# A change to a kernel

A Trainium2 kernel in Tile. Each change is traced through the code before it is run; then its result is given, and at the end why.

## The inputs

From the reference program:

~~~python
D_MODEL = 2048
BATCH = 1
SEQ = 256
DEPTH = 2
N_A = DEPTH // 2
N_B = DEPTH - N_A
N_HEADS = 16
HEAD_DIM = D_MODEL // N_HEADS
CONV_WIDTH = 3
D_FF = 4 * D_MODEL
BLOCK_Q = 128
NORM_EPS = 1e-6
kernel_name = "yoco_shortconv_stickbreaking_sandwich"
_drawn_inputs = setup_inputs
def setup_inputs(seed: int = 0) -> dict:
    key = jax.random.key(seed)
    ks = jax.random.split(key, 16)
    D = D_MODEL
    f32 = jnp.float32
    def nrm(k, shape, fan_in):
        return jax.random.normal(k, shape, f32) * (fan_in ** -0.5)
    def gain(k, shape):
        return 1.0 + 0.02 * jax.random.normal(k, shape, f32)
    return {
        "x": jax.random.normal(ks[0], (BATCH, SEQ, D), f32),
        "a_w_in": nrm(ks[1], (N_A, D, 3 * D), D),
        "a_conv_w": nrm(ks[2], (N_A, CONV_WIDTH, D), CONV_WIDTH),
        "a_w_out": nrm(ks[3], (N_A, D, D), D),
        "kv_norm_g": gain(ks[4], (D,)),
        "w_kv": nrm(ks[5], (D, 2 * D), D),
        "b_w_q": nrm(ks[6], (N_B, D, D), D),
        "b_w_o": nrm(ks[7], (N_B, D, D), D),
        "mix_pre_g": gain(ks[8], (DEPTH, D)),
        "mix_post_g": gain(ks[9], (DEPTH, D)),
        "mlp_pre_g": gain(ks[10], (DEPTH, D)),
        "mlp_post_g": gain(ks[11], (DEPTH, D)),
        "mlp_w_up": nrm(ks[12], (DEPTH, D, D_FF), D),
        "mlp_w_down": nrm(ks[13], (DEPTH, D_FF, D), D_FF),
    }
def setup_inputs(seed=0):
    import zlib
    import numpy as np
    out = dict(_drawn_inputs(seed))
    spreads = {}
    factors = {'kv_norm_g': 17.354, 'mix_post_g': 2.961, 'mlp_pre_g': 3.238, 'mlp_post_g': 3.686}
    for name, (base, spread) in spreads.items():
        noise = np.random.default_rng([zlib.crc32(name.encode()), seed]).standard_normal(out[name].shape)
        drawn = base * np.exp(spread * noise) if base else spread * noise
        out[name] = __import__('jax').numpy.asarray(drawn.astype(out[name].dtype))
    for name, factor in factors.items():
        out[name] = (out[name] * factor).astype(out[name].dtype)
    return out
~~~

## The kernel

This version passes the check below. Parts that the changes do not touch are left out, as marked.

~~~python
import numpy as np
import concourse.bass as bass
import concourse.tile as tile
from concourse import mybir
from concourse._compat import with_exitstack
F32 = mybir.dt.float32
F32R = mybir.dt.float32r
AF = mybir.ActivationFunctionType
ALU = mybir.AluOpType
P = 128
D = 2048
T = 256
NB = T // P
# ... lines 14 to 17 left out
LEAD = 6
CH = 8
CW = CH * P
HALF = CW // 2
EDGE = 4
# ... lines 23 to 31 stand in the diff
G_MIX0, G_KV, G_MIX1, G_C0, G_C1, G_C2, G_MLP0, G_MLP1 = range(8)
NG = 8
B_POST0, B_MPOST0, B_POST1, B_MPOST1 = range(4)
class Buf:
    def __init__(self, cls, shape, dt, name, bank=None):
        self.cls, self.shape, self.dt, self.name, self.bank = cls, shape, dt, name, bank
        self.slot = self.tile = self.home = None
        self.writes, self.reads, self.users, self.owner = [], [], [], None
    def col(self, a=0, b=None):
        b = self.shape[1] if b is None else b
        return View(self, [(a, b)], lambda t: t[:, a:b])
    def view(self, spans, ap):
        return View(self, spans, ap)
class View:
    def __init__(self, buf, spans, ap):
        self.buf, self.spans, self.ap = buf, spans, ap
    def w(self):
        return self.ap(self.buf.tile)
    def r(self):
        t = self.ap(self.buf.tile)
        return t.bitcast(F32) if self.buf.dt == F32R else t
    def as3(self, pattern, **sizes):
        return View(self.buf, self.spans, lambda t: self.ap(t).rearrange(pattern, **sizes))
    def bc(self, n):
        return View(self.buf, self.spans, lambda t: self.ap(t).unsqueeze(1).to_broadcast([P, n, self.spans[0][1] - self.spans[0][0]]))
    def on(self, f):
        return View(self.buf, self.spans, lambda t: f(self.ap(t)))
# ... lines 59 to 65 stand in the diff
    def __init__(self, slots):
        self.slots = slots
        self.tasks = []
        self.clock = 0.0
        self.banks = [None] * 8
        self.fifo = {c: [] for c in slots}
# ... lines 72 to 77 stand in the diff
        t.start = t.end = None
        for v in reads:
            b = v.buf
# ... lines 81 to 83 left out
            if not b.home:
                b.reads += [(p, q, t) for p, q in v.spans]
            b.users.append(t)
        for b in own:
# ... lines 88 to 93 stand in the diff
                for p, q in v.spans:
                    for a, z, w in b.writes + b.reads:
                        if a < q and p < z:
                            t.preds.add(w)
            for p, q in v.spans:
                b.writes = [e for e in b.writes if not (p <= e[0] and e[1] <= q)]
                b.reads = [e for e in b.reads if not (p <= e[0] and e[1] <= q)]
                b.writes.append((p, q, t))
# ... lines 102 to 111 stand in the diff
        return t
    def _own(self, b, t):
        b.owner = t
        t.allocs.append(b)
        if b.bank is not None:
            old = self.banks[b.bank]
            if old is not None:
                t.preds.update(old.users)
            self.banks[b.bank] = b
        elif b.cls is not None:
            self.fifo[b.cls].append(b)
    def place(self):
        tasks, sem = self.tasks, self.SEM
        for t in reversed(tasks):
            d = t.ideal if t.eng == "PE" and not t.side else (t.due if t.due is not None else t.ideal + 25.0)
# ... lines 127 to 133 stand in the diff
        for t in tasks:
            for b in t.allocs:
                live[b] = len(set(b.users))
        turn = {c: 0 for c in self.slots}
        ready = {e: [] for e in ("PE", "DVE", "ACT", "SP", "POOL")}
# ... lines 139 to 149 left out
        table = None
        def slot_time(t):
# ... lines 152 to 158 left out
            at = 0.0
            for c, n in need.items():
                if len(free[c]) < n:
# ... lines 162 to 167 stand in the diff
                if e == "PE":
                    cands = [t for t in lst if t.side]
                    if nxt < len(main) and main[nxt].left == 0:
# ... lines 171 to 221 left out
            for x in t.succs:
                x.left -= 1
                lat = sem if x.eng != e or t.kb else 0.0
                if x.eng == "PE" and x.side:
# ... lines 226 to 239 stand in the diff
                if not live[b] and b.bank is None and b.cls is not None:
                    free[b.cls].append((last_use[b] + sem, b.slot))
# ... lines 242 to 255 left out
def seven(stage, i, q, j):
    if stage == "up":
        return UP_SEVEN if (q, j) != (0, 0) else ()
# ... lines 259 to 266 stand in the diff
    nc = tc.nc
    ctx.enter_context(tc.manual_schedule(engines=None))
    const = ctx.enter_context(tc.tile_pool(name="const", bufs=1))
    pages = ctx.enter_context(tc.tile_pool(name="pages", bufs=1))
    psum = ctx.enter_context(tc.tile_pool(name="ps", bufs=1, space=bass.MemoryType.PSUM))
    plan = Plan(SLOTS)
    def home(shape, dt, name):
        b = Buf(None, shape, dt, name)
        b.home = True
        b.tile = const.tile(shape, dt, name=name)
        return b
    def page(cls, shape, dt, name):
        return Buf(cls, shape, dt, name)
    def bank(i, name):
        return Buf("ps", [P, 512], F32, name, bank=i)
# ... lines 282 to 284 left out
    ones = home([P, P], F32, "ones")
    later = home([P, P], F32, "later")
    causal = home([P, P], F32, "causal")
# ... lines 288 to 293 stand in the diff
    used = [0]
    def g(i, k):
        return gv.view([(i * KD + k, i * KD + k + 1)], lambda t: t[:, i, k : k + 1])
# ... lines 297 to 300 left out
    def sub(v, a, b):
        lo = v.spans[0][0]
        return v.buf.col(lo + a, lo + b)
# ... lines 304 to 311 left out
    def act(out_, in_, func, scale=1.0, bias=0.0, accum=None, **kw):
# ... lines 313 to 322 left out
    def tt(out_, a, b, op, **kw):
        return plan.task(
            "DVE", dve(width(out_)), lambda: nc.vector.tensor_tensor(out_.w(), a.r(), b.r(), op=op),
            [a, b], [out_], **kw
        )
    def stt(out_, a, s, b, op0, op1, **kw):
        return plan.task(
            "DVE", dve(width(out_)) + 0.06,
            lambda: nc.vector.scalar_tensor_tensor(out_.w(), a.r(), val(s), b.r(), op0=op0, op1=op1),
            vs(a, s, b), [out_], **kw
        )
    def ts(out_, a, s0, s1, op0, op1=None, **kw):
        def fn():
            more = {"op1": op1} if op1 is not None else {}
            nc.vector.tensor_scalar(out_.w(), a.r(), val(s0), val(s1), op0=op0, **more)
        return plan.task("DVE", dve(width(out_), False), fn, vs(a, s0, s1), [out_], **kw)
# ... lines 339 to 342 left out
    def load(out_, src, **kw):
        return plan.task("SP", 0.06, lambda: nc.sync.dma_start(out_.w(), src), [], [out_], kb=width(out_) * 0.5, **kw)
    def load_add(out_, src, **kw):
        return plan.task(
            "POOL", 1.2, lambda: nc.gpsimd.dma_start(out_.w(), src, accum_op=ALU.add), [out_], [out_],
            kb=width(out_), **kw
        )
    def store(dst, v, **kw):
        return plan.task("SP", 0.06, lambda: nc.sync.dma_start(dst, v.r()), [v], [], kb=width(v) * 0.5, **kw)
    def mm(out_, lhsT, rhs, dur, start=True, stop=True, side=False, skip=False, **kw):
        return plan.task(
            "PE", dur,
# ... lines 355 to 368 stand in the diff
    once("DVE", 0.1, lambda: nc.vector.memset(eps.tile[:], EPS), [eps.col()])
    once("DVE", 0.2, lambda: nc.vector.memset(mean.tile[:], 1.0 / D), [mean.col()])
# ... lines 371 to 382 left out
    def lower(lo, raw, hi, gain=None):
# ... lines 384 to 387 left out
    def raw_page(name):
        return page("raw", [P, CW], F32, name)
    def split(raw, name, a=0, b=CW, parts=1, gains=None):
        hi, lo = page("hi", [P, CW], F32R, "h" + name), page("lo", [P, CW], F32R, "l" + name)
        n = (b - a) // parts
        for j in range(parts):
            c = (a + j * n, a + (j + 1) * n)
            gain = gains[j] if gains else None
            act(hi.col(*c), raw.col(*c), AF.Copy, scale=1.0 if gain is None else gain)
            lower(lo.col(*c), raw.col(*c), hi.col(*c), gain)
        return hi, lo
    def chunk(w, c, name, parts=1, gains=None):
        raw = raw_page("r" + name)
# ... lines 401 to 403 left out
        return split(raw, name, parts=parts, gains=gains)
# ... lines 405 to 408 left out
    def blk(X, k, i, b):
        o = at4(k % 4, i, b)
        return X[k // 4].view([(o, o + P)], lambda t: t[:, k % 4, i, b, :])
    def both(X, k, i):
        o = at4(k % 4, i)
        return X[k // 4].view([(o, o + NB * P)], lambda t: t[:, k % 4, i, :, :])
# ... lines 415 to 454 stand in the diff
                nc.tensor.matmul(
                    ps.w(), a.w(), w.w(), start=first and j == 0, stop=last and j == 2, skip_group_check=skip
                )
        plan.task("PE", PROD, fn, [xh, xl, hi, lo] + ([] if first else [ps]), [ps])
    class Group:
        def __init__(self, name, w, base, n, X, banks, evict, ks=1, gains=None, XS=None, sevens=(), seeds=None, qbanks=None, start=None):
# ... lines 461 to 464 left out
        def acc(self, b, c):
            if (b, c) not in self.ps:
                self.ps[b, c] = bank(self.banks[b][c], f"acc{b}{c}")
                if self.seeds is not None:
                    act(self.ps[b, c].col(), self.seeds[b][c], AF.Copy)
                    self.begun.add((b, c))
            return self.ps[b, c]
# ... lines 472 to 481 left out
        def half(self, b, c, i, last):
            hi, lo = self.parts(i)
            ps = self.acc(b, c)
            for k in range(self.ks):
                a = (k if self.ks == 2 else c) * HALF
                kk = i * self.ks + k
                product(
                    ps.col(), blk(self.X, kk, 0, b), blk(self.X, kk, 1, b), hi.col(a, a + HALF), lo.col(a, a + HALF),
                    self.first((b, c)), last and k == self.ks - 1, self.seeds is not None or bool(self.sevens),
                )
        def unit(self, b, i, last=False):
            for c in range(len(self.banks[b])):
# ... lines 494 to 517 stand in the diff
            def s(f):
                return form(self.XS, j, 0, f), form(self.XS, j, 1, f)
            def q(i):
                if i not in self.qs:
                    self.qs[i] = bank(self.qbanks[i], f"q{i}")
                return self.qs[i].col()
            def prod(ps, key, xs, part, half):
                hi, lo = part
                c = slice(half * HALF, (half + 1) * HALF)
# ... lines 527 to 541 stand in the diff
            lastseven = [j for j in order if j in self.sevens][-1]
            for b in range(NB):
# ... lines 544 to 570 left out
        def finish(self, b, c):
            self.evict(b, c, self.ps.pop((b, c)).col())
# ... lines 573 to 602 left out
    def run(groups, enter=False, leave=False):
# ... lines 604 to 612 left out
        for gr, i in units[first:last]:
            if i == 0 and gr.start is not None:
                gr.start()
            for b in range(NB):
                gr.unit(b, i, i == gr.n - 1)
            if i == gr.n - 1:
                for b, c in gr.order_out():
# ... lines 620 to 630 stand in the diff
        def __init__(self, name, post, src, dst, gain=None, tbanks=(0, 1), sevens=(), last=False, then=None):
            self.name, self.src, self.dst, self.gain, self.tbanks, self.sevens, self.last = name, src, dst, gain, tbanks, sevens, last
            self.post_row, self.turn, self.then = post, 0, then
            self.ss = [small(4) for _ in range(NB)]
            self.bias = [small() for _ in range(NB)]
            self.r = [small() for _ in range(NB)]
# ... lines 637 to 654 stand in the diff
            if scale is None:
                tt(mg.col(), ps, gp, ALU.mult, soon=1.0)
# ... lines 657 to 665 left out
        def finish(self, b):
# ... lines 667 to 669 left out
            for c in range(4):
                h = self.cols(self.h[b], c)
                stt(h, self.mg[b][c].col(), r, h, ALU.mult, ALU.add, soon=2.0 + c)
                if self.last:
                    store(rows512(self.dst, b, c), h, soon=3.0 + c)
# ... lines 675 to 712 stand in the diff
            r = self.hs[b]
            if self.gain is None:
                act(r, sub(s, 0, 1), AF.Sqrt, bias=eps.col(), scale=1.0 / D)
# ... lines 716 to 719 left out
    def convolution():
        rot = {"i": -1}
# ... lines 722 to 738 stand in the diff
        w = ws["in"]
        def load_x(q):
# ... lines 741 to 765 left out
        def enter(k):
            xp, gain = xpair[k // 2].col(k % 2 * T, (k % 2 + 1) * T).as3("p (b t) -> p b t", b=NB), g(G_MIX0, k)
# ... lines 768 to 778 left out
        def statistics():
            tt(acc.col(0, T), acc.col(0, T), acc.col(T, 2 * T), ALU.add)
            ps = bank(LEAD - 1, "ms")
            mm(ps.col(0, T), mean.col(), acc.col(0, T), 0.44)
            act(rstd, ps.col(0, T), AF.Sqrt, bias=eps.col())
            recip(rstd)
# ... lines 785 to 791 stand in the diff
            v = vring()
            tt(sub(v, 2, T + 2), sx, rstd2, ALU.mult)
            c = convs()
# ... lines 795 to 801 left out
            src = sb.as3("p (b t) -> p b t", b=NB)
# ... lines 803 to 806 left out
        pss = [next_bank("lead") for _ in range(LEAD)]
# ... lines 808 to 818 left out
        for i in range(LEAD // 3, KD):
            new = []
# ... lines 821 to 832 left out
    y = convolution()
    SETS = ([[0, 1], [2, 3]], [[4, 5], [6, 7]])
# ... lines 835 to 841 stand in the diff
        return SETS[s], qset(1 - s)
# ... lines 843 to 849 stand in the diff
                    n = 2 * j + c
                    if add is None:
                        st = page("c2", [P, 512], F32, "relu")
                        act(st.col(), ps, AF.Relu, soon=1.5)
                        st = st.col()
                    else:
# ... lines 856 to 862 stand in the diff
                    else:
                        act(r.col(), tr.col(), AF.Relu, soon=4.0)
# ... lines 865 to 867 left out
                    src = r.col().as3("p (k t) -> p k t", k=4)
                    act(piece(hid, n, 0, b), src, AF.Copy, soon=9.0)
                    tt(piece(hid, n, 1, b), src, piece(hid, n, 0, b), ALU.subtract, soon=10.0)
                    raws[b] = r
# ... lines 872 to 878 stand in the diff
                gr = Group(
                    f"u{i}{q}{j}", ws[f"up{i}{q}"], j * KD, KD, before.X, banks, up_evict(j, banks),
                    XS=before.XS, sevens=seven("up", i, q, j), qbanks=qb,
                )
                run([gr], enter=(q, j) == (0, 0))
            def down_evict(j):
                def evict(b, c, ps, add=None, op=None):
# ... lines 886 to 890 left out
                    to = part[j][b][c].col()
# ... lines 892 to 898 left out
            for j in range(2):
                banks, qb = next_set()
                seeds = None if q == 0 else [[part[j][b][c].col() for c in range(2)] for b in range(NB)]
                gr = Group(
                    f"d{i}{q}{j}", ws[f"dn{i}{q}"], j * KD, KD, hid, banks, down_evict(j),
                    XS=hidS, sevens=seven("dn", i, q, j), seeds=seeds, qbanks=qb,
# ... lines 905 to 911 stand in the diff
    def sublayer(norms, j):
        return lambda b, c, ps: norms.post(b, 2 * j + c, ps)
    mix0 = Norms("mix0", B_POST0, x, hs, gain=G_MLP0, sevens=UP_SEVEN)
    kv = Norms("kv", B_MPOST0, hs, hs)
    mix1 = Norms("mix1", B_POST1, hs, hs, gain=G_MLP1, sevens=UP_SEVEN)
    end = Norms("end", B_MPOST1, hs, out, last=True)
    def two_groups(name, w, X, norms):
        grs = []
# ... lines 920 to 926 stand in the diff
    run(outs, leave=True)
    mlp(0, mix0, kv)
    W3 = T + P
# ... lines 930 to 933 left out
    def abank(name):
        kind = "z" if name == "z" else "other"
        rot[kind] += 1
        return bank((4 if kind == "z" else 6) + rot[kind] % 2, name)
    A = {}
    chain = [None]
    def tabled(t):
        if chain[0] is not None and chain[0] not in t.preds:
            t.preds.add(chain[0])
            chain[0].succs.append(t)
        chain[0] = t
# ... lines 945 to 967 stand in the diff
            [(lo, lo + P), (lo + 2 * P, lo + 3 * P)],
            lambda t: t[:, lo : lo + W3].rearrange("p (a b) -> p a b", b=P)[:, 0:3:2, :],
        )
    cc = causal.view([(0, P)], lambda t: t[:].unsqueeze(1).to_broadcast([P, 2, P]))
    def scores(hd):
        z = bank(4 + hd % 2, "z")
        def fn():
            nc.tensor.matmul(z.tile[:, :T], kview(hd, 0, P).w(), qview(hd, 0, T).w(), start=True, stop=True)
# ... lines 976 to 999 stand in the diff
        def fn():
            nc.tensor.matmul(ex.tile[:], later_r.tile[:], first.w(), start=True, stop=False)
            nc.tensor.matmul(
                ex.tile[:].rearrange("p (a t) -> p a t", a=2)[:, :, P:], ones_r.tile[:],
                second.w().rearrange("p (a t) -> p a t", a=2), start=False, stop=True,
            )
# ... lines 1006 to 1018 stand in the diff
            nc.tensor.matmul(ot.tile[:, P:T], vv[1].w(), sub(a, T, W3).w(), start=False, stop=True)
        plan.task("PE", 0.68, fn, [a] + vv, [ot.col(0, T)], side=True)
# ... lines 1021 to 1041 stand in the diff
                then()
        return evict
    def slots(j):
# ... lines 1045 to 1047 left out
        for p in (a, b):
# ... lines 1049 to 1054 left out
            if p and p - 1 < NH // 4:
                for hd in pair(p - 1):
                    mixed(hd)
# ... lines 1058 to 1063 stand in the diff
    def values(j):
        banks = [[0, 1], [2, 3]] if j else [[4, 5], [6, 7]]
        return Group(f"v{j}", ws[f"v{j}"], 0, KD, kv.X, banks, lambda b, c, ps: keep_v(b, 2 * j + c, ps), gains=k_gains(G_KV, 1))
    groups = [values(0)]
    for j in range(4):
        for i, (kind, scale) in enumerate((("k", lambda b: kv.hs[b]), ("q", lambda b: rq[b]))):
            n = 2 * j + i
            banks = [[(2 * n + b) % 4] for b in range(NB)]
# ... lines 1072 to 1076 left out
    groups[1].start = to_attention
    groups.append(values(1))
# ... lines 1079 to 1088 stand in the diff
    mlp(1, mix1, end)
    plan.settle()
    plan.place()
    table = [None]
# ... lines 1093 to 1110 left out
    ks, ns = zip(*order)
# ... lines 1112 to 1115 left out
def banded(w, cols=CW, sevens=None):
# ... lines 1117 to 1120 left out
    for gi, pairs in enumerate(sevens or ()):
# ... lines 1122 to 1127 left out
def kernel(**inputs):
# ... lines 1129 to 1141 left out
    rows = [a["mix_post_g"][0], a["mlp_post_g"][0], a["mix_post_g"][1], a["mlp_post_g"][1]]
# ... lines 1143 to 1160 left out
    ap = {
        k: nc.dram_tensor(k, v.shape, _mybir.dt.from_np(v.dtype), kind="ExternalInput").ap()
        for k, v in arrays.items()
    }
    hs = nc.dram_tensor("hs", (T, D), _mybir.dt.float32, kind="Internal").ap()
# ... lines 1166 to 1172 left out
~~~

## The check

Each version is built for the chip and then run in the instruction-level simulator with its race detector on. The run must end, and the outputs must be finite and agree with the reference within bounds. A version can fail by a data race, a semaphore race, a deadlock, NaN or inf, wrong values, a read of memory that it has not written, or a refusal by the build. The simulator fills memory that was never written with NaN and refuses most reads of bytes that still belong to an earlier tile. Tile gives a tile its slot at its first write; tiles of one tag take their slots in the order in which the code first writes them, while other ready work may be reordered; a deadlock over slots is found when the kernel is built.

## Change 1, to the kernel above

~~~diff
--- before.py
+++ after.py
@@ -23,9 +23,10 @@
 FIRST = 2
 QUARTERS = FF // D
 PAIRS = KD // 2
-SLOTS = {"raw": 6, "hi": 6, "lo": 6, "x8": 12, "c2": 15}
+SLOTS = {"raw": 8, "r2": 2, "hi": 6, "lo": 6, "x8": 8, "x4": 6, "c2": 14}
 DMA_US = 0.0034
 PROD = 0.681
+LATER = 14.0
 TABLES = {AF.Sqrt: "sqrt_and_others", AF.Exp: "exp_and_others", AF.Ln: "natural_log"}
 IN_N = [j * KD + i for i in range(KD) for j in range(3)]
 IN_ORDER = [(k, n) for k in range(KD) for n in IN_N[:LEAD]] + [(k, n) for n in IN_N[LEAD:] for k in range(KD)]
@@ -59,7 +60,7 @@
 class Task:
     __slots__ = (
         "eng", "dur", "fn", "preds", "succs", "left", "est", "deadline", "allocs", "frees", "start", "end",
-        "seq", "kb", "table", "side", "due", "ideal",
+        "seq", "kb", "table", "side", "due", "ideal", "begun", "heirs",
     )
 class Plan:
     SEM = 0.18
@@ -72,6 +73,7 @@
     def task(self, eng, dur, fn, reads=(), writes=(), side=False, soon=None, kb=0.0, table=None, own=(), after=()):
         t = Task()
         t.eng, t.dur, t.fn, t.seq = eng, dur, fn, len(self.tasks)
+        t.begun, t.heirs = set(), []
         t.preds, t.succs, t.allocs, t.kb, t.table, t.side = set(after), [], [], kb, table, side
         t.due = self.clock + soon if soon is not None else None
         t.ideal = self.clock
@@ -88,6 +90,8 @@
             self._own(b, t)
         for v in writes:
             b = v.buf
+            if b.home and b.name == "dump":
+                continue
             if b.owner is None:
                 self._own(b, t)
             else:
@@ -102,10 +106,14 @@
             b.users.append(t)
         for v in (*reads, *writes):
             if v.buf.owner.__class__ is Task:
-                t.preds.add(v.buf.owner)
+                t.begun.add(v.buf.owner)
         t.preds.discard(t)
+        t.begun -= t.preds
+        t.begun.discard(t)
         for p in t.preds:
             p.succs.append(t)
+        for p in t.begun:
+            p.heirs.append(t)
         self.tasks.append(t)
         if eng == "PE":
             self.clock += dur
@@ -127,7 +135,7 @@
             for s in t.succs:
                 d = min(d, s.deadline - t.dur - sem)
             t.deadline = d
-            t.left = len(t.preds)
+            t.left = len(t.preds) + len(t.begun)
             t.est = 0.0
         free = {c: [(0.0, i) for i in range(n)] for c, n in self.slots.items()}
         live = {}
@@ -162,6 +170,14 @@
                     return None
                 at = max(at, free[c][n - 1][0])
             return at
+        def free_to_go(x):
+            lst = ready[x.eng]
+            i = len(lst)
+            if x.eng == "SP":
+                i = 0
+                while i < len(lst) and lst[i].deadline <= x.deadline:
+                    i += 1
+            lst.insert(i, x)
         while done < len(tasks):
             best = None
             for e, lst in ready.items():
@@ -226,14 +242,12 @@
                     lat += 0.35
                 x.est = max(x.est, t.end + lat)
                 if x.left == 0:
-                    lst = ready[x.eng]
-                    if x.eng == "SP":
-                        i = 0
-                        while i < len(lst) and lst[i].deadline <= x.deadline:
-                            i += 1
-                        lst.insert(i, x)
-                    else:
-                        lst.append(x)
+                    free_to_go(x)
+            for x in t.heirs:
+                x.left -= 1
+                x.est = max(x.est, s + 0.01)
+                if x.left == 0:
+                    free_to_go(x)
             for b in t.frees:
                 live[b] -= 1
                 last_use[b] = max(last_use.get(b, 0.0), t.end)
@@ -259,8 +273,8 @@
     if stage == "dn":
         return DN_SEVEN if (q, j) != (QUARTERS - 1, 1) else ()
     return ()
-UP_SEVEN = ()
-DN_SEVEN = ()
+UP_SEVEN = (0, 1)
+DN_SEVEN = (0, 1)
 SUMS_BY_DMA = ()
 @with_exitstack
 def trunk(ctx, tc, x, xT, vecs, rows, ws, hs, out):
@@ -288,6 +302,7 @@
     ident = home([P, P], F32, "ident")
     later_r = home([P, P], F32R, "later_r")
     ones_r = home([P, P], F32R, "ones_r")
+    dump = home([P, 512], F32, "dump")
     stats = home([P, 256], F32, "stats")
     stats.home = False
     stats.owner = True
@@ -355,14 +370,15 @@
             lambda: nc.tensor.matmul(out_.w(), lhsT.w(), rhs.w(), start=start, stop=stop, skip_group_check=skip),
             [lhsT, rhs] + ([] if start else [out_]), [out_], side=side, **kw
         )
-    def transposes(ps, src, n=4):
+    def transposes(tos, srcs):
         def fn():
-            for j in range(n):
+            for j, (to, src) in enumerate(zip(tos, srcs)):
                 nc.tensor.matmul(
-                    ps.w()[:, j * P : (j + 1) * P], src.r()[:, j * P : (j + 1) * P], ident.tile[:],
-                    is_transpose=True, start=j == 0, stop=True, skip_group_check=True,
+                    to.w(), src.r(), ident.tile[:], is_transpose=True, start=j == 0, stop=True, skip_group_check=True
                 )
-        return plan.task("PE", 0.109 * n, fn, [src, ident.col()], [ps], side=True)
+        return plan.task("PE", 0.109 * len(tos), fn, srcs + [ident.col()], tos, side=True)
+    def transposed(to, src):
+        transposes([to.col(j * P, (j + 1) * P) for j in range(4)], [sub(src, j * P, (j + 1) * P) for j in range(4)])
     def once(eng, dur, fn, writes, reads=()):
         return plan.task(eng, dur, fn, reads, writes)
     plan.task("ACT", 0.1, lambda: nc.scalar.dma_start(gv.tile[:], vecs.rearrange("p (g k) -> p g k", g=NG)), [], [gv.view([(0, NG * KD)], None)])
@@ -415,40 +431,31 @@
     def piece(X, c, i, b):
         return X[c].view([(at4(k, i, b), at4(k, i, b) + P) for k in range(4)], lambda t: t[:, :, i, b, :])
     FORM = {"s2": 0, "s4": 1, "s3": 2, "s1": 3}
-    def forms_tile(name):
-        return page("x8", [P, 2, 2, 4, P], F32R, name)
     def form(XS, j, i, f):
-        p, f = j % 2, FORM[f]
-        o = ((p * 2 + i) * 4 + f) * P
-        return XS[j // 2].view([(o, o + P)], lambda t: t[:, p, i, f, :])
-    def make_forms(XS, c, pairs, r0, r1, name):
+        o = (i * 4 + FORM[f]) * P
+        return XS[j].view([(o, o + P)], lambda t: t[:, i, FORM[f], :])
+    def make_forms(XS, pairs, r0, r1, name):
+        lo, n = pairs[0] % 2, len(pairs)
         def part(r, k):
-            lo = (pairs[0] % 2) * 2
-            n = len(pairs)
             return r.view(
-                [((lo + 2 * p + k) * P, (lo + 2 * p + k + 1) * P) for p in range(n)],
-                lambda t: t.rearrange("p (q k t) -> p q k t", k=2, t=P)[:, lo // 2 : lo // 2 + n, k, :],
+                [((lo + p) * 2 * P + k * P, (lo + p) * 2 * P + (k + 1) * P) for p in range(n)],
+                lambda t: t.rearrange("p (q k t) -> p q k t", k=2, t=P)[:, lo : lo + n, k, :],
             )
         a11, a12, a21, a22 = part(r0, 0), part(r0, 1), part(r1, 0), part(r1, 1)
         tt(a22, a21, a22, ALU.subtract)
         tt(a21, a21, a11, ALU.subtract)
         tt(a11, a11, a22, ALU.subtract)
         tt(a12, a12, a11, ALU.subtract)
-        XS[c] = forms_tile(name)
-        for r, f in ((r0, 0), (r1, 2)):
-            lo, n = pairs[0] % 2, len(pairs)
-            src = r.view(
-                [(lo * 2 * P, (lo + n) * 2 * P)], lambda t: t.rearrange("p (q k t) -> p q k t", k=2, t=P)[:, lo : lo + n]
-            )
-            hi, lw = [
-                XS[c].view(
-                    [(((lo + p) * 2 + i) * 4 * P + f * P, ((lo + p) * 2 + i) * 4 * P + (f + 2) * P) for p in range(n)],
-                    lambda t, i=i: t[:, lo : lo + n, i, f : f + 2, :],
-                )
-                for i in range(2)
-            ]
-            act(hi, src, AF.Copy)
-            tt(lw, src, hi, ALU.subtract)
+        for j in pairs:
+            XS[j] = page("x4", [P, 2, 4, P], F32R, f"{name}{j}")
+            for r, f in ((r0, 0), (r1, 2)):
+                src = r.col(j % 2 * 2 * P, (j % 2 + 1) * 2 * P).as3("p (k t) -> p k t", k=2)
+                hi, lw = [
+                    XS[j].view([((i * 4 + f) * P, (i * 4 + f + 2) * P)], lambda t, i=i, f=f: t[:, i, f : f + 2, :])
+                    for i in range(2)
+                ]
+                act(hi, src, AF.Copy)
+                tt(lw, src, hi, ALU.subtract)
     def product(ps, xh, xl, hi, lo, first, last, skip):
         def fn():
             for j, (a, w) in enumerate(((xh, hi), (xh, lo), (xl, hi))):
@@ -494,24 +501,21 @@
                 self.half(b, c, i, last)
         def seven(self, j, last):
             w, base = self.w, self.base + 2 * j
-            r0, r1, r2, r3 = [raw_page(f"r{self.name}{j}{z}") for z in "abcd"]
-            by_dma = j in SUMS_BY_DMA
-            load(r0.col(), w[base], own=(r0, r1, r2, r3))
-            if by_dma:
-                load(r1.col(0, HALF), w[base + 1][:, :HALF])
-                load(
-                    r2.view([(0, CW)], lambda t: t.rearrange("p (a n) -> p a n", a=2)),
-                    w[base + 1][:, HALF:].unsqueeze(1).to_broadcast([P, 2, HALF]),
-                )
-                load_add(r2.col(), w[base])
+            r0, r1, r2 = [raw_page(f"r{self.name}{j}{z}") for z in "abc"]
+            r3 = page("r2", [P, HALF], F32, f"r{self.name}{j}d")
+            load(r0.col(), w[base], own=(r0, r1, r2))
+            load(r1.col(), w[base + 1])
+            b11, b22, b21, b12 = r0.col(0, HALF), r0.col(HALF, CW), r1.col(0, HALF), r1.col(HALF, CW)
+            t1, t2, t3, t4 = r2.col(0, HALF), r2.col(HALF, CW), b12, r3.col()
+            if j in SUMS_BY_DMA:
+                load(t1, w[base + 1][:, HALF:])
+                load_add(t1, w[base][:, :HALF])
+                load_add(t3, w[base][:, HALF:])
             else:
-                load(r1.col(), w[base + 1])
-                tt(
-                    r2.view([(0, CW)], lambda t: t.rearrange("p (a n) -> p a n", a=2)),
-                    r1.col(HALF, CW).bc(2), r0.view([(0, CW)], lambda t: t.rearrange("p (a n) -> p a n", a=2)), ALU.add,
-                )
-            tt(r3.col(0, HALF), r2.col(0, HALF), r0.col(HALF, CW), ALU.add)
-            tt(r3.col(HALF, CW), r3.col(0, HALF), r1.col(0, HALF), ALU.add)
+                tt(t1, b12, b11, ALU.add)
+                tt(t3, b12, b22, ALU.add)
+            tt(t2, t1, b22, ALU.add)
+            tt(t4, t2, b21, ALU.add)
             X, k = self.X, 2 * j
             def a(b, q):
                 return blk(X, k + q, 0, b), blk(X, k + q, 1, b)
@@ -527,15 +531,15 @@
                 product(ps, *xs, hi.col(c.start, c.stop), lo.col(c.start, c.stop), self.first(key), last, True)
             x2 = split(r2, f"{self.name}{j}c")
             prod(q(5), "q5", s("s1"), x2, 0)
-            prod(q(7), "q7", s("s3"), x2, 1)
+            prod(q(6), "q6", s("s2"), x2, 1)
             x0 = split(r0, f"{self.name}{j}a")
             prod(q(1), "q1", a(0, 0), x0, 0)
             prod(self.acc(0, 1).col(), (0, 1), s("s4"), x0, 1)
-            x3 = split(r3, f"{self.name}{j}d")
-            prod(q(6), "q6", s("s2"), x3, 0)
-            prod(self.acc(1, 0).col(), (1, 0), a(1, 1), x3, 1)
-            x1 = split(r1, f"{self.name}{j}b", 0, HALF)
+            x1 = split(r1, f"{self.name}{j}b")
+            prod(q(7), "q7", s("s3"), x1, 1)
             prod(self.acc(0, 0).col(), (0, 0), a(0, 1), x1, 0)
+            x3 = split(r3, f"{self.name}{j}d", 0, HALF)
+            prod(self.acc(1, 0).col(), (1, 0), a(1, 1), x3, 0)
         def mixed(self):
             order = turns(self.sevens, PAIRS)
             self.qs = {}
@@ -620,11 +624,14 @@
                     gr.finish(b, c)
         if leave:
             gr = groups[-1]
-            for b in range(NB):
-                for c in range(2):
-                    for i in range(gr.n - EDGE, gr.n):
-                        gr.half(b, c, i, i == gr.n - 1)
-                    gr.finish(b, c)
+            for c in range(2):
+                for i in range(gr.n - EDGE, gr.n):
+                    gr.half(0, c, i, i == gr.n - 1)
+                gr.finish(0, c)
+            for i in range(gr.n - EDGE, gr.n):
+                gr.unit(1, i, i == gr.n - 1)
+            for c in range(2):
+                gr.finish(1, c)
     def rows512(ap, b, c):
         return ap[b * P : (b + 1) * P, c * 512 : (c + 1) * 512]
     class Norms:
@@ -637,18 +644,19 @@
             self.sq = [small(4) for _ in range(NB)]
             self.hs = [small() for _ in range(NB)]
             self.mg = [[None] * 4 for _ in range(NB)]
-            self.X, self.XS, self.raw = [None] * 4, [None] * 4, {}
+            self.X, self.XS, self.raw, self.tr = [None] * 4, {}, {}, {}
             self.h = None
         def prepare(self):
-            self.gpost = page("x8", [P, D], F32, "gpost")
-            load(self.gpost.col(), rows[self.post_row])
-            self.h = [page("x8", [P, D], F32, f"hh{b}") for b in range(NB)]
+            self.gpost = [page("x4", [P, CW], F32, "gpost") for _ in range(2)]
+            for z, t in enumerate(self.gpost):
+                load(t.col(), rows[self.post_row][:, z * CW : (z + 1) * CW])
+            self.h = [[page("x4", [P, CW], F32, f"hh{b}{z}") for z in range(2)] for b in range(NB)]
             for b in range(NB):
-                load(self.h[b].col(), self.src[b * P : (b + 1) * P, :])
+                for z, t in enumerate(self.h[b]):
+                    load(t.col(), self.src[b * P : (b + 1) * P, z * CW : (z + 1) * CW])
         def cols(self, t, c):
-            return t.col(c * 512, (c + 1) * 512)
+            return t[c // 2].col(c % 2 * 512, (c % 2 + 1) * 512)
         def post(self, b, c, ps, scale=None):
-            dump = page("c2", [P, 512], F32, "dump")
             mg = self.mg[b][c] = page("c2", [P, 512], F32, "mg")
             act(dump.col(), ps, AF.Square, scale=1.0 if scale is None else scale, accum=sub(self.ss[b], c, c + 1), soon=1.0)
             gp = self.cols(self.gpost, c)
@@ -675,38 +683,63 @@
                 else:
                     self.enter(b, c, h)
             if not self.last:
-                store(self.dst[b * P : (b + 1) * P, :], self.h[b].col(), soon=25.0)
+                for z, t in enumerate(self.h[b]):
+                    store(self.dst[b * P : (b + 1) * P, z * CW : (z + 1) * CW], t.col(), soon=25.0)
                 self.squares(b)
                 if b == NB - 1:
                     for c in sorted({j // 2 for j in self.sevens}):
-                        make_forms(self.XS, c, [j for j in self.sevens if j // 2 == c], self.raw[0, c], self.raw[1, c], "us")
+                        make_forms(self.XS, [j for j in self.sevens if j // 2 == c], self.raw[0, c], self.raw[1, c], "us")
         def enter(self, b, c, h):
             if self.X[c] is None:
                 self.X[c] = operand(f"u{c}")
-            ps = bank(self.tbanks[self.turn % len(self.tbanks)], "tr")
-            self.turn += 1
-            transposes(ps.col(), h)
             if any(j // 2 == c for j in self.sevens):
                 self.raw[b, c] = page("c2", [P, 512], F32, "uraw")
-            if self.gain is None:
-                src = ps.col().as3("p (k t) -> p k t", k=4)
-                act(piece(self.X, c, 0, b), src, AF.Copy)
-                tt(piece(self.X, c, 1, b), src, piece(self.X, c, 0, b), ALU.subtract)
+            def new():
+                self.turn += 1
+                return bank(self.tbanks[(self.turn - 1) % len(self.tbanks)], "tr")
+            def turned(k, src, bs):
+                wide = len(bs) == NB
+                hi, lw = [both(self.X, k, i) if wide else blk(self.X, k, i, bs[0]) for i in range(2)]
+                src = src.as3("p (b t) -> p b t", b=NB) if wide else src
+                gain = g(self.gain, k)
+                act(hi, src, AF.Copy, scale=gain)
+                stt(lw, src, gain, hi, ALU.mult, ALU.subtract)
+            def raw(k, src, b):
+                if (b, c) in self.raw and k // 2 in self.sevens:
+                    act(self.raw[b, c].col(k % 4 * P, (k % 4 + 1) * P), src, AF.Copy, scale=g(self.gain, k), soon=20.0)
+            ks = range(4 * c, 4 * c + 4)
+            if c == 0 or self.gain is None:
+                ps = new()
+                transposes([ps.col(j * P, (j + 1) * P) for j in range(4)], [sub(h, j * P, (j + 1) * P) for j in range(4)])
+                if self.gain is None:
+                    src = ps.col().as3("p (k t) -> p k t", k=4)
+                    act(piece(self.X, c, 0, b), src, AF.Copy)
+                    tt(piece(self.X, c, 1, b), src, piece(self.X, c, 0, b), ALU.subtract)
+                    return
+                for k in ks:
+                    turned(k, ps.col(k % 4 * P, (k % 4 + 1) * P), (b,))
+                for k in ks:
+                    raw(k, ps.col(k % 4 * P, (k % 4 + 1) * P), b)
                 return
-            for k in range(4 * c, 4 * c + 4):
-                j = k % 4
-                src, gain = ps.col(j * P, (j + 1) * P), g(self.gain, k)
-                act(blk(self.X, k, 0, b), src, AF.Copy, scale=gain)
-                stt(blk(self.X, k, 1, b), src, gain, blk(self.X, k, 0, b), ALU.mult, ALU.subtract)
-            if (b, c) in self.raw:
-                for k in range(4 * c, 4 * c + 4):
-                    if k // 2 in self.sevens:
-                        j = k % 4
-                        act(self.raw[b, c].col(j * P, (j + 1) * P), ps.col(j * P, (j + 1) * P), AF.Copy, scale=g(self.gain, k), soon=4.0)
+            if b == 0:
+                self.wait = getattr(self, "wait", {})
+                self.wait[c] = h
+                return
+            pss = [new(), new()]
+            for z in range(2):
+                transposes(
+                    [pss[z].col((m * NB + e) * P, (m * NB + e + 1) * P) for m in range(2) for e in range(NB)],
+                    [sub((self.wait[c], h)[e], (2 * z + m) * P, (2 * z + m + 1) * P) for m in range(2) for e in range(NB)],
+                )
+                for m in range(2):
+                    turned(4 * c + 2 * z + m, pss[z].col(m * NB * P, (m + 1) * NB * P), (0, 1))
+            for k in ks:
+                for e in range(NB):
+                    o = (k % 2 * NB + e) * P
+                    raw(k, pss[k % 4 // 2].col(o, o + P), e)
         def squares(self, b):
             s = self.sq[b]
             for c in range(4):
-                dump = page("c2", [P, 512], F32, "dump")
                 act(dump.col(), self.cols(self.h[b], c), AF.Square, accum=sub(s, c, c + 1), soon=25.0)
             tt(sub(s, 0, 2), sub(s, 0, 2), sub(s, 2, 4), ALU.add)
             tt(sub(s, 0, 1), sub(s, 0, 1), sub(s, 1, 2), ALU.add)
@@ -722,17 +755,17 @@
         def next_bank(name):
             rot["i"] += 1
             return bank(rot["i"] % 8, name)
-        store_a, store_b, store_c = [page("x8", [P, D], F32, f"tmp{z}") for z in "abc"]
-        def ring(buf, base, n, cols):
+        stores = [page("x4", [P, CW], F32, f"tmp{z}") for z in range(5)]
+        def ring(places):
             at = {"i": -1}
             def take():
                 at["i"] += 1
-                o = base + at["i"] % n * cols
-                return buf.col(o, o + cols)
+                return places[at["i"] % len(places)]
             return take
-        sums, halves = ring(store_a, 0, LEAD + 2, T), ring(store_b, 0, 3, T)
-        convs, vring = ring(store_b, 3 * T, 2, T), ring(store_c, 0, 2, T + 2)
-        rstd, rstd2 = store_b.col(5 * T, 6 * T), store_b.col(6 * T, 7 * T)
+        quarter = [stores[z].col(q * T, (q + 1) * T) for z in range(4) for q in range(4)]
+        vplaces = [stores[4].col(z * (T + 2), (z + 1) * (T + 2)) for z in range(2)]
+        sums, halves, convs, vring = ring(quarter[:8]), ring(quarter[8:11]), ring(quarter[11:13]), ring(vplaces)
+        rstd, rstd2 = quarter[13], quarter[14]
         u = [operand(f"u{c}") for c in range(4)]
         acc = page("c2", [P, 2 * T], F32, "sumsq")
         xpair, wsplit = {}, {}
@@ -785,7 +818,7 @@
             tt(rstd2, rstd, rstd, ALU.mult)
             state["scale"] = True
         for o in (0, T + 2):
-            v = store_c.col(o, o + 2)
+            v = stores[4].col(o, o + 2)
             plan.task("DVE", 0.1, lambda v=v: nc.vector.memset(v.w(), 0.0), [], [v])
         def conv_tile(i, sx, sc, sb):
             tt(sx, sx, sc, ALU.mult)
@@ -835,7 +868,7 @@
     def qset(s):
         (a, b), (c, d) = SETS[s]
         return {5: a, 7: b, 1: c, 6: d}
-    side = {"set": 0}
+    side = {"set": 1}
     def next_set():
         s = side["set"]
         side["set"] = 1 - s
@@ -843,7 +876,7 @@
     def mlp(i, before, after):
         part = [[[None] * 2 for _ in range(NB)] for _ in range(2)]
         for q in range(QUARTERS):
-            hid, hidS, raws = [None] * 4, [None] * 4, {}
+            hid, hidS, raws = [None] * 4, {}, {}
             dn_sevens = sorted({p for j in range(2) for p in seven("dn", i, q, j)})
             def up_evict(j, banks):
                 def evict(b, c, ps, add=None, op=None):
@@ -856,7 +889,7 @@
                         st = add
                         tt(st, ps, add, op, soon=1.5)
                     tr = bank(banks[b][c], "tr")
-                    transposes(tr.col(), st)
+                    transposed(tr, st)
                     r = page("c2", [P, 512], F32, "hid")
                     if add is None:
                         act(r.col(), tr.col(), AF.Square, soon=4.0)
@@ -872,7 +905,7 @@
                     if b == NB - 1:
                         pairs = [p for p in dn_sevens if p // 2 == n]
                         if pairs:
-                            make_forms(hidS, n, pairs, raws[0], raws[1], "hs")
+                            make_forms(hidS, pairs, raws[0], raws[1], "hs")
                 return evict
             for j in range(2):
                 banks, qb = next_set()
@@ -905,7 +938,7 @@
                 )
                 leave = (q, j) == (QUARTERS - 1, 1)
                 if leave:
-                    after.tbanks = [SETS[side["set"]][b][c] for b in range(2) for c in range(2)]
+                    after.tbanks = [banks[b][c] for b in range(NB) for c in range(2)]
                 if q == QUARTERS - 1 and j == 0:
                     after.prepare()
                 run([gr], leave=leave)
@@ -920,7 +953,7 @@
         for j in range(2):
             banks, _ = next_set()
             grs.append(Group(f"{name}{j}", w, j * KD, KD, X, banks, sublayer(norms, j)))
-        norms.tbanks = [SETS[side["set"]][b][c] for b in range(2) for c in range(2)]
+        norms.tbanks = [banks[b][c] for b in range(NB) for c in range(2)]
         return grs
     outs = two_groups("o", ws["out"], y, mix0)
     outs[0].start = mix0.prepare
@@ -945,23 +978,22 @@
         return t
     def to_attention():
         masks()
-        A["k"] = page("x8", [P, D], F32, "kT")
-        A["q"] = page("x8", [P, D], F32, "qT")
-        A["l"] = page("x8", [P, D], F32, "lb")
+        A["k"] = [page("x4", [P, CW], F32, "kT") for _ in range(2)]
+        A["q"] = page("x4", [P, CW], F32, "qT")
+        A["l"] = [page("x4", [P, CW], F32, "lb") for _ in range(3)] + [page("c2", [P, 512], F32, "lb") for _ in range(2)]
         A["g"] = page("x8", [P, D], F32R, "gone")
-        A["l2"] = [page("c2", [P, 512], F32, "lb") for _ in range(3)]
+        A["t"], A["m"] = [page("c2", [P, 512], F32, z) for z in ("tk", "lm")]
         for b in range(NB):
             r = small()
             ts(r, kv.hs[b], float(P) ** -0.5, None, ALU.mult)
             rq.append(r)
     def kview(hd, a, b):
-        o0 = (hd // 4) % 2 * 4 * T + hd % 4 * T
-        return A["k"].col(o0 + a, o0 + b)
+        return A["k"][(hd // 4) % 2].col(hd % 4 * T + a, hd % 4 * T + b)
     def qview(hd, a, b):
         return A["q"].col(hd % 4 * T + a, hd % 4 * T + b)
     def lb(hd):
         i = hd % 8
-        return A["l"].col(i * W3, (i + 1) * W3) if i < 5 else A["l2"][i - 5].col(0, W3)
+        return A["l"][i // 2].col(i % 2 * W3, (i % 2 + 1) * W3) if i < 6 else A["l"][i - 3].col(0, W3)
     def diagonal(v_):
         lo = v_.spans[0][0]
         return v_.buf.view(
@@ -976,24 +1008,24 @@
             nc.tensor.matmul(z.tile[:, T:W3], kview(hd, P, T).w(), qview(hd, P, T).w(), start=True, stop=True)
         plan.task("PE", 0.68, fn, [kview(hd, 0, T), qview(hd, 0, T)], [z.col(0, W3)], side=True)
         e = lb(hd)
-        act(e, z.col(0, W3), AF.Abs, soon=2.0)
-        tabled(act(e, e, AF.Exp, scale=-1.0, soon=3.0))
+        act(e, z.col(0, W3), AF.Abs, soon=LATER + 2.0)
+        tabled(act(e, e, AF.Exp, scale=-1.0, soon=LATER + 3.0))
         logs[hd] = z, e
     def log_sigmoids(hds):
         for hd in hds:
             z, e = logs[hd]
             zz = z.col(0, W3)
-            tabled(act(e, e, AF.Ln, bias=1.0, soon=4.0))
-            stt(e, zz, 0.0, e, ALU.min, ALU.subtract, soon=5.0)
-            lm = A["q"].col(3 * 512, 3 * 512 + W3)
-            tt(lm, e, zz, ALU.subtract, soon=6.0)
-            tt(diagonal(lm), diagonal(lm), cc, ALU.mult, soon=7.0)
+            tabled(act(e, e, AF.Ln, bias=1.0, soon=LATER + 4.0))
+            stt(e, zz, 0.0, e, ALU.min, ALU.subtract, soon=LATER + 5.0)
+            lm = A["m"].col(0, W3)
+            tt(lm, e, zz, ALU.subtract, soon=LATER + 6.0)
+            tt(diagonal(lm), diagonal(lm), cc, ALU.mult, soon=LATER + 7.0)
             f0 = hd % 2 * 512
             first, second = A["g"].col(f0, f0 + 512), A["g"].col(1024 + f0, 1024 + f0 + T)
             gone[hd] = first, second
             for part, src, n in ((first, sub(lm, 0, T), T), (second, sub(lm, T, W3), P)):
-                act(sub(part, 0, n), src, AF.Copy, soon=8.0)
-                tt(sub(part, n, 2 * n), src, sub(part, 0, n), ALU.subtract, soon=9.0)
+                act(sub(part, 0, n), src, AF.Copy, soon=LATER + 8.0)
+                tt(sub(part, n, 2 * n), src, sub(part, 0, n), ALU.subtract, soon=LATER + 9.0)
     def weights(hd):
         e, (first, second) = logs[hd][1], gone.pop(hd)
         ex, ey = abank("ex"), abank("ey")
@@ -1006,13 +1038,13 @@
             nc.tensor.matmul(ey.tile[:, :T], later_r.tile[:], second.w(), start=True, stop=True)
         plan.task("PE", 0.5, fn, [first, second, later_r.col(), ones_r.col()], [ex.col(), ey.col(0, T)], side=True)
         for a in range(2):
-            tt(sub(e, 0, T), sub(e, 0, T), ex.col(a * T, (a + 1) * T), ALU.add, soon=2.0)
-            tt(sub(e, T, W3), sub(e, T, W3), ey.col(a * P, (a + 1) * P), ALU.add, soon=3.0)
-        tabled(act(e, e, AF.Exp, soon=4.0))
-        tt(diagonal(e), diagonal(e), cc, ALU.mult, soon=5.0)
-    def mixed(hd):
+            tt(sub(e, 0, T), sub(e, 0, T), ex.col(a * T, (a + 1) * T), ALU.add, soon=LATER + 2.0)
+            tt(sub(e, T, W3), sub(e, T, W3), ey.col(a * P, (a + 1) * P), ALU.add, soon=LATER + 3.0)
+        tabled(act(e, e, AF.Exp, soon=LATER + 4.0))
+        tt(diagonal(e), diagonal(e), cc, ALU.mult, soon=LATER + 5.0)
+    def mixed(hd, at=None):
         a = logs.pop(hd)[1]
-        ot = abank("o")
+        ot = abank("o") if at is None else bank(at, "o")
         vv = [v[b][hd // 4].col(hd % 4 * P, (hd % 4 + 1) * P) for b in range(NB)]
         def fn():
             nc.tensor.matmul(ot.tile[:, :T], vv[0].w(), sub(a, 0, T).w(), start=True, stop=False)
@@ -1021,21 +1053,23 @@
         if o[hd // 4] is None:
             o[hd // 4] = operand("o4")
         src = ot.col(0, T).as3("p (b t) -> p b t", b=NB)
-        act(both(o, hd, 0), src, AF.Copy, soon=2.0)
-        tt(both(o, hd, 1), src, both(o, hd, 0), ALU.subtract, soon=3.0)
+        act(both(o, hd, 0), src, AF.Copy, soon=LATER + 2.0)
+        tt(both(o, hd, 1), src, both(o, hd, 0), ALU.subtract, soon=LATER + 3.0)
     def keep_v(b, c, ps):
         v[b][c] = page("c2", [P, 512], F32, "v")
-        act(v[b][c].col(), ps, AF.Copy, scale=kv.hs[b], soon=2.0)
+        if b == 0 or c < 2:
+            act(v[b][c].col(), ps, AF.Copy, scale=kv.hs[b], soon=2.0)
+        else:
+            ts(v[b][c].col(), ps, kv.hs[b], None, ALU.mult, soon=2.0)
     def heads_of(j, kind, scale, then=None):
         def evict(b, c, ps):
-            t = A["q"].col(2 * 512, 3 * 512)
+            t = A["t"].col()
             act(t, ps, AF.Copy, scale=scale(b), soon=1.0)
             tr = abank("tr")
-            transposes(tr.col(), t)
-            base = (j % 2 * 4 * T) if kind == "k" else 0
-            to = A[kind].view(
-                [(base + m * T + b * P, base + m * T + (b + 1) * P) for m in range(4)],
-                lambda s: s[:, base : base + 4 * T].rearrange("p (k t) -> p k t", k=4)[:, :, b * P : (b + 1) * P],
+            transposed(tr, t)
+            to = (A["k"][j % 2] if kind == "k" else A["q"]).view(
+                [(m * T + b * P, m * T + (b + 1) * P) for m in range(4)],
+                lambda s: s[:, :].rearrange("p (k t) -> p k t", k=4)[:, :, b * P : (b + 1) * P],
             )
             copy(to, tr.col().as3("p (k t) -> p k t", k=4), soon=2.5)
             if b == 1 and then:
@@ -1058,6 +1092,7 @@
         if j == 3:
             for hd in pair(b):
                 weights(hd)
+            tabled(plan.task("ACT", 0.05, lambda: None, table=TABLES[AF.Sqrt]))
             A["rest"] = [hd for p in range(NH // 4, NH // 2) for hd in pair(p)]
     def k_gains(i, tiles):
         return lambda c: [g(i, (c * tiles + m) % KD) for m in range(tiles)]
@@ -1079,10 +1114,10 @@
     def keep_v1(b, c, ps):
         keep_v(b, 2 + c, ps)
         if (b, c) == (1, 1):
-            for hd in A["rest"]:
-                mixed(hd)
+            for n, hd in enumerate(A["rest"]):
+                mixed(hd, 4 + n % 4)
     groups[-1].evict = keep_v1
-    side["set"] = 1
+    side["set"] = 0
     wos = two_groups("wo", ws["wo"], o, mix1)
     wos[0].start = mix1.prepare
     run(groups + wos, enter=True, leave=True)
~~~

### Trace

**Step 1. Hunks in order.**
- `SLOTS`: raw 6→8, new r2 2, x8 12→8, new x4 6, c2 15→14; `LATER` added.
- `Task`/`Plan`: `begun`/`heirs`; a buffer's owner must have started, not ended; writes to `dump` go untracked.
- `free_to_go` factors out the ready-list insert.
- `UP_SEVEN`, `DN_SEVEN` become `(0, 1)`, so the seven-product path runs.
- `dump` becomes a constant tile; `transposes` takes lists.
- `form`/`make_forms`: one x4 page per pair.
- `seven`: r2, r3 and the product order rearranged.
- `run(leave)`: block 0 per column, then block 1 by unit.
- - `Norms`: gpost and h split in x4 halves; `enter` pairs both blocks for c ≥ 1 when there is a gain; `tbanks` now the group's own banks.
- Convolution scratch in five x4 pages; starting bank set flipped.
- Attention buffers in x4/c2 pages; `soon` values raised by `LATER`; an empty ACT task; late `mixed` on banks 4..7; some V evictions on DVE.

**Step 2. Space.** Bytes per partition: raw 8·4096 = 32768, r2 2·2048 = 4096, hi and lo 6·4096 each = 49152, x8 8·8192 = 65536, x4 6·4096 = 24576, c2 14·2048 = 28672. Sum 204800. Visible constants: six [P, P] tiles 3072, dump 2048, stats 1024; gv is 8·16·4 = 512, mean 512 if [P, P], eps 32 when padded. Sum 7200; total 212000. The Trainium skill's SBUF page gives about 208 KiB usable, about 212800. That leaves about 800 bytes. Lines 282 to 284 are not printed, but three names used later (gv, eps, mean) fit there.

**Step 3. `dump`.** Does the `continue` break ownership? `dump.owner` stays None, so the later `owner.__class__ is Task` test is false. Its writers are all `act(dump.col(), ...)`, one engine, and nobody reads it. It is still a tile, so Tile orders its accesses by itself. No fault.

**Step 4. `begun`.** An heir is released by `x.left -= 1` in `t.heirs` with `x.est = max(x.est, s + 0.01)`, so it is placed after its owner's start. `left` counts `len(t.preds) + len(t.begun)`, and each set is decremented by its own list. If `tabled` later adds a pred that is also in `begun`, both lists count it and both release it. Overlapping accesses keep their `preds`. The hardware waits come from Tile, not from the plan. Closed.

**Step 5. `seven` arithmetic.** Old: r2 = (b12+b11, b12+b22), r3 = (b12+b11+b22, that + b21). New: `t1 = b12+b11`, then `t3` over b12 = b12+b22, `t2 = t1+b22`, `t4 = t2+b21`. t1 reads b12 before t3 overwrites it; the span tracking orders them. Products: q5 uses s1·t1, q6 s2·t2, q7 s3·t3 (r1 half 1), (0,0) uses b21 (r1 half 0), (1,0) uses t4 (r3 half 0). Each matches the old pairing. `split(r3, ..., 0, HALF)` reads only the 512 written columns. `own=(r0, r1, r2)` takes 3 of 8 raw slots; r3 uses class r2. The combining code at 544 to 570 is not printed.

**Step 6. Forms.** With pairs [0, 1], lo = 0 and n = 2. Spans for p = 1, k = 1 are 384..512, inside the [P, 512] page. `XS[j]` is [P, 2, 4, P], 1024 columns; `(i*4+f)*P` for i = 1, f = 2 ends at 1024. `form` reads the same offsets. Keys 0 and 1 are written by `make_forms` before the groups use them; the first up group takes `()`. In `Norms`, c = 0 is the only raw chunk and its path calls `raw(k, ...)` for k = 0..3, covering both pages.

**Step 7. x4, x8 and c2 counts.** `prepare` needs 2 + 4 = 6 x4 pages. In q = 3 it follows the last up groups, so the `us` forms are free; `hs` forms hold 2 until the j = 0 down group has read them. The last h loads wait for that, and this group's posts need only gpost. At `make_forms` gpost is done: 4 + 2 = 6. Attention takes kT 2 + qT 1 + lb 3 = 6, kT and qT released by the last `scores`, lb by the late `mixed` calls recorded before `mix1.prepare`. For x8: kv.X 4, gone 1, o[0], o[1] give 7; o[2], o[3] come after `values(1)` has read kv.X. In the MLP, X 4 + hid 4 = 8. For c2: attention 2 + 2 + 8 V pages = 12. No circular hold appears in these.

**Step 8. Attention and convolution indices.** `lb`: i = 0..5 uses l[0..2], offsets 0 or 384, ending at 768; i = 6, 7 uses l[3], l[4]. `lm` needs 384 of 512. Last `quarter` used is 14 of 16. Ring memsets hit `stores[4]` at 0 and 258, where `vplaces` lie. `ts` on PSUM with one PSUM tensor input is legal for VectorE by the skill's PSUM page. The empty ACT task touches no memory; its emission code is not printed.

**Step 9. `tbanks` equal to the leaving group's banks.** Could a transpose take a bank still accumulating? For mix0 and mix1, block 0 takes one turn (c = 0, banks[0][0], already evicted); c = 1..3 only set `self.wait`. Block 1 comes after both its columns are recorded as finished, so banks[0][1], [1][0], [1][1] are past their accumulation. Closed for these.

For kv, `self.gain is None`, so block 0 takes four turns: banks 0, 1, 2, 3. The last down group's set is 0 (start 1, two out groups, then sixteen), so banks 2 and 3 hold block 1. If `finish(0)` runs at c = 3 (the call is in unprinted lines 657 to 665), tr on bank 2 gets `old.users` without block 1's last four units or its evictions.

**Step 10. Does that meet the schedule?** Block 1's remaining work is 4·2 products of 0.681, about 5.4 µs, all recorded as main PE work whose deadline is `ideal`; the transposes are `side` without `soon`, due at ideal + 25. The kv transposes first need Square, sums, Sqrt, reciprocal and per-column `stt` at about 0.7 µs each, putting column 2 near 4 to 5 µs. Main work is the more urgent, and block 1's evictions carry `soon=1.0`, while the copies out of tr are due much later. With evictions placed ahead of those copies, Tile's release of the old tile delays the transpose without a cycle. A transpose placed ahead of a remaining product would wait on a later entry of its own queue and deadlock. The PE choice at lines 171 onward is not printed.

**Step 11. Late banks.** `mixed(hd, 4 + n % 4)` uses 4..7, while `values(1)` and the first wo group use 0..3; wo1 then takes 4..7 after them. mlp1's first up group takes 0..3, apart from mix1's transposes. Consistent.

**Step 12. Weighing.** The arithmetic, indices and slots hold, and space fits by about 800 bytes. The riskiest new access is kv's block 0 transposes on banks 2 and 3; the closest thing to a closing line is the `t.ideal` deadline for main PE work against `t.ideal + 25.0` for side work. That closes by priority and timing, not by a dependency. A pass is forecast, with deadlock as the leading alternative.

Verdict before the run: it passes the check (chance of passing: 62 in 100).

### Result

The version deadlocked.

~~~text
DeadlockException: Deadlock detected!
Tile tr_9088 (needed by I-9089, InstMatmult from kernel.py::376) is waiting for a slot of tag 'b2' of pool 'ps' (bufs=1); all of that tag's slots are held by acc10_8643.
Tile rv012_9155 (needed by I-9156, InstDMACopy from kernel.py::359) is waiting for a slot of tag 'raw7' of pool 'pages' (bufs=1); all of that tag's slots are held by rv04_8934.
If the tiles on a line above must be live at the same time, raise bufs= for their tag or give some of them another tag.
  line 1202, in kernel: with _tile.TileContext(nc) as tc:
~~~

## Trying a fix

Step 9 found it: tr_9088, from line 376, takes bank b2 while acc10_8643, block 1's first accumulator, still awaits products. The raw7 line (rv012_9155, rv04_8934) is likely its consequence. kv's transposes may use only banks[0], evicted by then; the next group's set stays free.

~~~diff
--- before.py
+++ after.py
@@ -939,5 +939,5 @@
                 leave = (q, j) == (QUARTERS - 1, 1)
                 if leave:
-                    after.tbanks = [banks[b][c] for b in range(NB) for c in range(2)]
+                    after.tbanks = [banks[0][c] for c in range(2)]
                 if q == QUARTERS - 1 and j == 0:
                     after.prepare()
~~~

kv's block 0 transposes now alternate over banks 0 and 1, whose accumulators have all their products and evictions recorded, so old.users covers everything to wait for. Block 1 reuses the same two. Only the two copies out of each tr gate its successor, and no space is added. end makes no transposes, and mix0 and mix1 keep their lists. A second fault behind this one, in attention's pages or left-out lines, is the main risk. Chance of passing: 80 in 100.

The patched version passed the check.

The run confirms that keeping `kv`'s transposes on `banks[0]` ends the deadlock; the patched version was not run on a chip. The patch cures the fault but gives up banks 2 and 3 for block 1 too, where they are safe by then; `new()` could narrow block 0 alone. Of the forecast's "two copies", one is `tt(..., ALU.subtract)`. That all evictions are recorded by then rests on left-out lines 657 to 665.

## Why change 1 failed

The deciding rule is the order of recording. In `_own`, `t.preds.update(old.users)` sees just the users recorded so far, so a use recorded afterwards gets no edge to the bank's new tile. The other half is the wait itself: the transpose cannot take bank 2 before the last use of `acc10`, and a use of `acc10` that stands behind the transpose in PE's queue can never run. That the plan placed them in this order is inferred from the message, since part of the PE choice is left out. Before the change, `SETS[side["set"]]` gave the transposes the other set, where no accumulator was open.

On a chip. The build stops while the instructions are being ordered, so no program exists and nothing reaches a chip.

The trace in hindsight. Steps 10 and 12 went wrong. Step 9 had found the exact access, and step 10 even stated the deadlock but judged main work the more urgent; step 12 then closed it "by priority and timing" with `t.ideal + 25.0`. That value is only a starting deadline. The printed `d = min(d, s.deadline - t.dur - sem)` pulls it down through successors, and these transposes feed copies that feed the values groups' main products, whose deadline is `ideal`. The copies in step 10 cannot be assumed late either.

Priority was no barrier in any case: `cands = [t for t in lst if t.side]` admits every ready side task, while the main product joins only if `main[nxt].left == 0`. Step 10's own figures, column 2 ready at 4 to 5 µs against about 5.4 µs of remaining work, put the transpose inside the dangerous window. The missing edges left the fatal order open, and these figures made it the likely one.

Step 9's clearing of mix0 and mix1 stands: the patched version leaves their `norms.tbanks` as they were and passes. It passes with the same slot counts too, so no second fault lay behind the first for this check.

To carry over. When a plan hands a PSUM bank to a new tile from a snapshot of the old tile's users, check that no use of the old tile is recorded afterwards, unless something else orders that use before the new tile. Deadlines and estimated times do not replace the missing dependency.
